# A change to a kernel

A Trainium2 kernel in raw Bass for eight cores. Each change is traced through the code before it is run; then its result is given, and at the end why.

## The inputs

From the reference program:

~~~python
D_MODEL = 1024
BATCH = 4
SEQ = 4096
DEPTH = 1
HGRN_HEADS = 4
HGRN_KEY_DIM = 128
HGRN_VAL_DIM = (D_MODEL // 2) // HGRN_HEADS
HGRN_KEY_WIDTH = HGRN_HEADS * HGRN_KEY_DIM
HGRN_WIDTH = HGRN_HEADS * HGRN_VAL_DIM
CHUNK = 64
POOL_WINDOWS = (2, 4, 8, 16)
POOL_GROUPS = len(POOL_WINDOWS)
POOL_WIDTH = D_MODEL - HGRN_WIDTH
POOL_GROUP_DIM = POOL_WIDTH // POOL_GROUPS
POOL_MAX_W = max(POOL_WINDOWS)
MIX_WIDTH = HGRN_WIDTH + POOL_WIDTH
IN_WIDTH = 2 * HGRN_KEY_WIDTH + 2 * HGRN_WIDTH + POOL_WIDTH
MEM_LEN = 256
XATTN_HEADS = 4
XATTN_HEAD_DIM = D_MODEL // XATTN_HEADS
D_FF = 4 * D_MODEL
EPS = 1e-6
def setup_inputs(seed: int = 0) -> dict:
    key = jax.random.key(seed)
    ks = jax.random.split(key, 24)
    f32 = jnp.float32
    def dense(k, shape, fan_in):
        return jax.random.normal(k, shape, f32) * (fan_in ** -0.5)
    def gain(k, shape):
        return 1.0 + 0.02 * jax.random.normal(k, shape, f32)
    return {
        "x": jax.random.normal(ks[0], (BATCH, SEQ, D_MODEL), f32),
        "mem": jax.random.normal(ks[1], (BATCH, MEM_LEN, D_MODEL), f32),
        "norm_mix_g": gain(ks[2], (DEPTH, D_MODEL)),
        "w_in": dense(ks[3], (DEPTH, D_MODEL, IN_WIDTH), D_MODEL),
        "lb_logits": 0.5 * jax.random.normal(ks[4], (DEPTH + 1, HGRN_KEY_WIDTH), f32),
        "hgrn_norm_g": gain(ks[5], (DEPTH, HGRN_HEADS, HGRN_VAL_DIM)),
        "w_pool": dense(ks[6], (DEPTH, POOL_GROUPS, POOL_GROUP_DIM, POOL_GROUP_DIM), POOL_GROUP_DIM),
        "pool_scale": gain(ks[7], (DEPTH, POOL_WIDTH)),
        "w_out": dense(ks[8], (DEPTH, MIX_WIDTH, D_MODEL), MIX_WIDTH),
        "norm_x_g": gain(ks[9], (DEPTH, D_MODEL)),
        "norm_mem_g": gain(ks[10], (DEPTH, D_MODEL)),
        "w_xq": dense(ks[11], (DEPTH, D_MODEL, XATTN_HEADS, XATTN_HEAD_DIM), D_MODEL),
        "w_xk": dense(ks[12], (DEPTH, D_MODEL, XATTN_HEADS, XATTN_HEAD_DIM), D_MODEL),
        "w_xv": dense(ks[13], (DEPTH, D_MODEL, XATTN_HEADS, XATTN_HEAD_DIM), D_MODEL),
        "w_xo": dense(ks[14], (DEPTH, XATTN_HEADS, XATTN_HEAD_DIM, D_MODEL), D_MODEL),
        "norm_ffn_g": gain(ks[15], (DEPTH, D_MODEL)),
        "w_ff1": dense(ks[16], (DEPTH, D_MODEL, D_FF), D_MODEL),
        "w_ff2": dense(ks[17], (DEPTH, D_FF, D_MODEL), D_FF),
        "final_norm_g": gain(ks[18], (D_MODEL,)),
    }
~~~

## The kernel

This version passes the check below. Parts that the changes do not touch are left out, as marked.

~~~python
import contextlib
import numpy as np
import concourse.bass as bass
import concourse.mybir as mybir
from concourse.bass_utils import run_bass_kernel_spmd
F32 = mybir.dt.float32
BF16 = mybir.dt.bfloat16
AF = mybir.ActivationFunctionType
ALU = mybir.AluOpType
AX = mybir.AxisListType
D = 1024
NTOK = 2048
# ... lines 13 to 15 left out
NORMS = (["P0", "P1", "P2", "P3", "M", "m0", "m1", "m2", "m3"] + [f"X{a}" for a in range(4)]
         + [f"F{a}" for a in range(4)] + [f"Z{a}" for a in range(4)])
NI = {n: i for i, n in enumerate(NORMS)}
SUMMED = ("X1", "X2", "X3", "F0", "F1")
GAIN = {"P": G_MIX, "M": G_MEM, "m": G_MIX, "X": G_X, "F": G_FFN, "Z": G_FIN}
# ... lines 21 to 28 left out
def build_program():
# ... lines 30 to 55 left out
    with es:
        def sb(name, shape, dt):
            return es.enter_context(nc.sbuf_tensor("sb_" + name, list(shape), dt))
        def sem(name):
            return nc.alloc_semaphore(name=name)
# ... lines 61 to 63 left out
        ident = sb("ident", [128, 128], BF16)
# ... lines 65 to 134 left out
        PT = [view(60.5, 8192, BF16, "p (j t) -> p j t", j=8), view(32, 8192, BF16, "p (j t) -> p j t", j=8)]
        pe_f = [view(48 + 4 * i, 4096, F32, "p (h m) -> p h m", h=4) for i in range(2)]
        pn = [view(56 + 2 * i, 2048, BF16, "p (h m) -> p h m", h=4) for i in range(2)]
# ... lines 138 to 157 left out
        psum = es.enter_context(nc.psum_tensor("psum", [128, 8, 512], F32))
        bank = [psum[:, b, :] for b in range(8)]
        bank_bf = [psum[:, b, :].bitcast(BF16) for b in range(8)]
# ... lines 161 to 165 left out
        full = [sem(f"bank_full{b}") for b in range(8)]
# ... lines 167 to 190 left out
        s_nln = sem("norm_ln")
        s_rs = sem("norm_rs")
        s_hT = sem("hT")
        s_th = sem("tanh_f")
        s_ln = sem("log_f")
        s_scan = sem("scan")
        s_ext = sem("extract")
        s_sub = sem("sub")
        s_exs = sem("exp_small")
        s_ed = sem("exp_d")
        s_ec = sem("exp_c")
        s_q = sem("silu_q")
        s_g = sem("silu_g")
        s_qe = sem("qe")
        s_ke = sem("ke")
        s_q2 = sem("q2")
        s_qx = sem("qx")
        s_kx = sem("kx")
        s_kd = sem("kd")
        s_kdT = sem("kdT")
        s_va = sem("v_act")
        s_vd = sem("v_dve")
        s_sT = sem("sT")
        s_stp = sem("state_prefix")
        s_st = sem("state")
        s_sbf = sem("state_bf")
        s_osq = sem("o_sq")
        s_oln = sem("o_ln")
        s_oex = sem("o_rs")
        s_og = sem("o_gate")
        s_mix = sem("mixed")
        s_pb = sem("pbuf")
        s_pw = sem("pool_step")
        s_halo = sem("halo0")
        s_wps = sem("wps")
        s_wfa = sem("w_fold_act")
        s_wfd = sem("w_fold_dve")
        s_res = sem("resid")
        s_kva = sem("kv_act")
        s_kvd = sem("kv_dve")
        s_mx = sem("neg_max")
# ... lines 232 to 238 stand in the diff
            return 16 * m + 8 * (h // 2) + 2 * n + h % 2 + 1
        def hT_n(n, kc=7):
            return 8 * NI[n] + kc + 1
        def res_out(m, dc):
            return 8 * m + dc + 1
        def res_x(a, dc):
            return 32 + 8 * a + dc + 1
        def res_f(c, dc):
            return 64 + 8 * c + dc + 1
        def res_h(half, d2):
            return 64 + 8 * 15 + 4 * half + d2 + 1
        def pool_places():
            at, c = {}, 0
            for m in range(4):
                for g in range(4):
                    c += 1
                    at[m, g, "head"] = c
                for g in range(4):
                    c += g + 1
                    at[m, g, "sum"] = c
                    c += 2 if m == 0 else 1
                    at[m, g, "mean"] = c
                    c += 1
                    at[m, g, "pooled"] = c
                    c += 1
                    at[m, g, "halo"] = c
            return at
        pw = pool_places()
        fills = {}
        n_full = [0] * 8
        emptied = [[] for _ in range(8)]
        place = {}
        def pe_prog(pe):
            ring = {"G": [0, 1, 2], "P": [0, 1, 2, 3, 4, 5], "OB": [3, 4], "ST": [5, 6], "OS": [5, 6, 3, 4],
                    "OUT": [3, 4, 5, 6, 0, 1, 2], "L2": [2], "LO": [5, 6, 3, 4, 2], "L01": [0, 1], "L34": [3, 4], "S": [0, 1, 2, 3],
                    "X": [4, 5, 6], "F0": [0, 1, 2, 3], "F": [0, 1, 2, 3, 4, 5]}
            def take(key, name, *read):
                i = place.get(name, 0)
                place[name] = i + 1
                b = ring[name][i % len(ring[name])]
                for s, n in emptied[b]:
                    pe.wait_ge(s, n)
                emptied[b] = list(read)
                n_full[b] += 1
                fills[key] = (b, n_full[b])
                return b
            def need_hT(n, kc=7):
                pe.wait_ge(s_hT, hT_n(n, kc))
            def sums(n, kc):
# ... lines 288 to 292 left out
                elif n == "P0":
                    pe.wait_ge(s_sq0d if kc % 2 else s_sq0a, kc // 2 + 1)
                elif n == "P1" and kc % 2:
# ... lines 296 to 303 left out
            def proj(key, name, read, w, c0, src):
                b = take(key, name, read)
                for kc in range(8):
                    ins = pe.matmul(bank[b], w[:, kc, c0:c0 + 128], src[:, kc, :], start=(kc == 0), stop=(kc == 7))
                ins.then_inc(full[b], 1)
# ... lines 309 to 314 left out
            def v_proj(T, n, name):
                w = in_w(IN_V)
                b = take(("v", T, n), name, ((s_vd if n % 2 else s_va), 2 * T + n // 2 + 1))
# ... lines 318 to 320 left out
                ins.then_inc(full[b], 1)
# ... lines 322 to 324 left out
            def kd_T(T, p, name):
                b = take(("kdT", T, p), name, (s_kdT, 2 * T + p + 1))
                if T < 4:
                    pe.wait_ge(s_ke, 2 * T + p + 1)
                else:
                    pe.wait_ge(s_kd, 2 * (T - 4) + p + 1)
                for hh in range(2):
                    for n in range(4):
                        lo = 512 * hh + 128 * n
                        ins = pe.transpose(bank_bf[b][:, lo:lo + 128], (kdp[p] if T < 4 else kd)[:, hh, 128 * n:128 * n + 128], ident[:])
                ins.then_inc(full[b], 1)
            def prefix_states(T, p):
                need_v(T)
                pe.wait_ge(s_kdT, 2 * T + p + 1)
                b = take(("pf", T, p), "P", (s_stp, 4 * T + 2 * p + 2))
# ... lines 340 to 344 left out
                ins.then_inc(full[b], 1)
            def f_chunks(T):
                w = in_w(IN_F)
                bb = [take(("f", T, h), "P", (s_th, 4 * T + h + 1)) for h in range(2)]
                for kc in range(8):
                    need_hT(f"P{T}", kc)
                    for h in range(2):
                        ins = pe.matmul(bank[bb[h]], w[:, kc, 128 * h:128 * h + 128], hT[T % 2][:, kc, :], start=(kc == 0),
                                        stop=(kc == 7))
                        if kc == 7:
                            ins.then_inc(full[bb[h]], 1)
# ... lines 356 to 368 left out
            for T in range(1, 4):
# ... lines 370 to 373 left out
                elif T == 3:
# ... lines 375 to 394 left out
            b = take(("halo",), "P", (s_halo, 1))
# ... lines 396 to 399 left out
            ins.then_inc(full[b], 1)
            need_hT("M")
            def kv_proj(nm, w, place0):
                for jp in range(4):
                    if jp % 2 == 0:
                        pe.wait_ge(kv_in[nm][jp // 2], 16)
                    b = take((nm, jp), "P", ((s_kvd if jp % 2 else s_kva), place0 + jp // 2 + 1))
# ... lines 407 to 411 left out
                    ins.then_inc(full[b], 1)
# ... lines 413 to 421 left out
            def fold_attention():
# ... lines 423 to 426 left out
                for i in range(8):
                    h, mc = divmod(i, 2)
                    for half in range(2):
                        b = take(("VO", i, half), "P", ((s_kvd if half else s_kva), 4 + i + 1))
                        for e in range(2):
                            ins = pe.matmul(bank[b], vT[:, 2 * h + e, 128 * mc:128 * mc + 128], xo_w[half][:, 2 * h + e, :],
                                            start=(e == 0), stop=(e == 1))
                        ins.then_inc(full[b], 1)
                for dc in range(8):
                    if dc % 4 == 0:
                        pe.wait_ge(kv_in["xq"][dc // 4], 16)
                    for hp in range(2):
                        b = take(("A", dc, hp), "P", ((s_kvd if hp else s_kva), 12 + dc + 1))
# ... lines 440 to 445 left out
                        ins.then_inc(full[b], 1)
            def p_proj(m):
                w = in_w(IN_P)
                src = hT[m % 2]
                bb = [take(("p", m, g), "G", (s_pb, 4 * m + g + 1)) for g in range(3)]
                for kc in range(8):
                    need_hT(f"m{m}", kc)
                    for g in range(3):
                        ins = pe.matmul(bank[bb[g]], w[:, kc, 128 * g:128 * g + 128], src[:, kc, :], start=(kc == 0),
                                        stop=(kc == 7))
                        if kc == 7:
                            ins.then_inc(full[bb[g]], 1)
                proj(("p", m, 3), "G", (s_pb, 4 * m + 4), w, 384, src)
            def scores(m, h, name):
                b = take(("sc", m, h), name, (s_sT, 4 * m + h + 1))
                pe.wait_ge(s_ke, 2 * (4 + m) + h // 2 + 1)
                pe.wait_ge(s_qe, 4 * m + h + 1)
# ... lines 463 to 468 left out
                ins.then_inc(full[b], 1)
            def updates(m, p):
# ... lines 471 to 473 left out
                for hh in range(2):
                    h = 2 * p + hh
                    b = take(("st", m, h), "ST", (s_st, st_n(m, h, 3)))
# ... lines 477 to 479 left out
                    ins.then_inc(full[b], 1)
            def chain(m, p, name="OB"):
                ob = [take(("ob", m, 2 * p + hh), name, (s_og, 4 * m + 2 * p + hh + 1), (s_osq, 4 * m + 2 * p + hh + 1))
# ... lines 483 to 485 left out
                for n in range(4):
                    lo = 128 * n
                    for hh in range(2):
# ... lines 489 to 494 left out
                        if n == 3:
                            ins.then_inc(full[ob[hh]], 1)
            def o_sums(m, p):
                for hh in range(2):
                    h = 2 * p + hh
                    b = take(("os", m, h), "OS", (s_mix, 4 * m + h + 1))
                    pe.wait_ge(s_osq, 4 * m + h + 1)
                    pe.matmul(bank[b], ones[:], osq[:, hh, :], start=True, stop=True).then_inc(full[b], 1)
            def fold():
# ... lines 504 to 506 left out
                for g in range(4):
                    for half in range(2):
                        b = take(("wf", half, g), "G", ((s_wfd if half else s_wfa), g + 1))
                        pe.matmul(bank[b], wps[:, g, :], wreg[:, OUT0 + half, 4 + g, :], start=True,
                                  stop=True).then_inc(full[b], 1)
            def out_proj(m, dc, name):
                b = take(("out", m, dc), name, (s_res, res_out(m, dc)))
# ... lines 514 to 525 left out
                ins.then_inc(full[b], 1)
            def body(i):
                m = i - 1
                T = 4 + i
                nxt = f"m{i + 1}" if i < 3 else "X0"
# ... lines 531 to 555 left out
                chain(m, 0)
                head("q", 0)
                sums(nxt, 0)
                head("q", 1)
                sums(nxt, 1)
                kd_T(4 + m, 1, "G")
                scores(m, 2, "G")
                scores(m, 3, "G")
                head("q", 2)
                sums(nxt, 2)
                head("q", 3)
                sums(nxt, 3)
                updates(m, 1)
                head("g", 0)
                sums(nxt, 4)
                head("g", 1)
                sums(nxt, 5)
                if i == 1:
                    fold()
                chain(m, 1)
                o_sums(m, 0)
                head("g", 2)
                sums(nxt, 6)
                head("g", 3)
                sums(nxt, 7)
                o_sums(m, 1)
                for n in range(4):
                    v_proj(T, n, "G")
                if i < 3:
                    p_proj(i + 1)
                for dc in range(8):
                    out_proj(m, dc, "OUT")
            p_proj(0)
            for i in range(4):
                body(i)
            def att_scores(a, n, name, pairs=(0, 1)):
                need_hT(f"X{a}")
                pe.wait_ge(a_in, 16)
                k = 4 * a + n
                for hp in pairs:
                    b = take(("S", a, n, hp), name, (s_p, 4 * k + 2 * hp + 2))
                    for kc in range(8):
# ... lines 598 to 614 stand in the diff
                                    stop=(j == 7))
                ins.then_inc(full[b], 1)
            kd_T(7, 0, "L2")
            scores(3, 0, "L01")
            scores(3, 1, "L01")
            updates(3, 0)
            att_scores(0, 0, "L34")
            chain(3, 0, "L01")
            kd_T(7, 1, "L2")
            scores(3, 2, "ST")
# ... lines 625 to 640 stand in the diff
            def ff1(c, fc, name):
                q, a = divmod(c, 4)
                need_hT(f"F{a}")
                u = FFI["1", q, fc // 4]
                pe.wait_ge(ff_in[u], 16)
                proj(("ff1", c, fc), name, (s_relu, 8 * c + fc + 1), ffw[FFW[u][3]], 128 * (fc % 4), hf[a])
            def ff2(c, dc):
                q = c // 4
                u = FFI["2", q, dc // 4]
                pe.wait_ge(ff_in[u], 16)
                w = ffw[FFW[u][3]]
                b = take(("ff2", c, dc), "F", (s_res, res_f(c, dc)))
                for fc in range(8):
                    pe.wait_ge(s_u, 8 * c + fc + 1)
                    ins = pe.matmul(bank[b], w[:, fc, 128 * (dc % 4):128 * (dc % 4) + 128], uT[c % 2][:, fc, :],
                                    start=(fc == 0), stop=(fc == 7))
                ins.then_inc(full[b], 1)
# ... lines 658 to 680 stand in the diff
            for c in range(16):
                if c < 15:
                    for fc in range(8):
                        ff1(c + 1, fc, "F")
                        if c < 2:
                            sums(f"F{c + 2}", fc)
                if c < 15:
                    for dc in range(8):
                        ff2(c, dc)
                        if c > 12 and dc < 4:
                            sums(f"Z{c - 13}", 2 * dc)
                            sums(f"Z{c - 13}", 2 * dc + 1)
            def ff2_half(half, d2):
                b = take(("ff2h", half, d2), "F", (s_res, res_h(half, d2)))
                u = FFI["2", 3, d2 // 2]
                pe.wait_ge(ff_in[u], 16)
                w = ffw[FFW[u][3]]
                for j in range(2):
                    c0 = 128 * ((2 * d2 + j) % 4)
                    for fc in range(8):
                        pe.wait_ge(s_u, 8 * 15 + fc + 1)
                        ins = pe.matmul(bank[b][:, 256 * j:256 * j + 256], w[:, fc, c0:c0 + 128],
                                        uT[1][:, fc, 256 * half:256 * half + 256], start=(fc == 0), stop=(fc == 7))
                ins.then_inc(full[b], 1)
            def sums_half(half, d2):
                if d2 == 0:
                    need_hT(("Z1", "Z2")[half])
                pe.wait_ge(s_sqz, 24 + 4 * half + d2 + 1)
                for j in range(2):
                    ins = pe.matmul(bank[6 + half][:, 0:256], ones[:],
                                    sq[d2 % 2][:, 256 * j:256 * j + 256], start=(d2 == 0 and j == 0),
                                    stop=(d2 == 3 and j == 1))
                ins.then_inc(s_sum, 1)
            for d2 in range(4):
                ff2_half(0, d2)
                for kc in ((0, 1), (2, 3, 4), (5, 6, 7), ())[d2]:
                    sums("Z2", kc)
            for d2 in range(4):
                ff2_half(1, d2)
                sums_half(0, d2)
            for d2 in range(4):
                sums_half(1, d2)
        def act_prog(a):
            def wait_full(key):
                b, n = fills[key]
                a.wait_ge(full[b], n)
                return b
# ... lines 728 to 735 left out
            def tanh_f(T, h):
                if T >= 2:
                    a.wait_ge(s_ke, 2 * (T - 2 if T <= 4 else T - 1) + h // 2 + 1)
                b = wait_full(("f", T, h))
                a.activation(out=th_of(T)[:, h, :], in_=bank[b], func=AF.Tanh, scale=0.5).then_inc(s_th, 1)
            def ln_f(T, p):
                for h in (2 * p, 2 * p + 1):
# ... lines 743 to 746 left out
                    else:
                        a.wait_ge(s_scan, 4 * 4)
                        if T > 4:
                            a.wait_ge(s_qe, 4 * (T - 4) + h - 1)
                    a.activation(out=lb_of(T - 4, p)[:, h % 2, :], in_=th_of(T)[:, h, :], func=AF.Ln, scale=lsc[h],
                                 bias=lbi[h]).then_inc(s_ln, 1)
            def copy_v(T, n):
# ... lines 754 to 756 left out
                elif T:
                    wait_full(("ob", T - 5, 3))
                a.copy(vtok[:, n, :], bank[b]).then_inc(s_va, 1)
            def kdT_copy(T, p):
# ... lines 761 to 764 left out
                a.copy(kdT.rearrange("p h n k -> p (h n k)"), bank_bf[b]).then_inc(s_kdT, 1)
# ... lines 766 to 811 left out
            a.copy(halo[:].rearrange("p g t -> p (g t)"), bank[b][:, 0:64]).then_inc(s_halo, 1)
            def flat(ap, jp):
                return ap[:, 2 * jp:2 * jp + 2, :].rearrange("p j m -> p (j m)")
            for jp in (0, 2):
                b = wait_full(("xk", jp))
                a.copy(flat(kT, jp), bank[b]).then_inc(s_kva, 1)
            kdT_copy(3, 0)
            rs("m0")
            for jp in (0, 2):
                b = wait_full(("xv", jp))
                a.copy(flat(vT, jp), bank[b]).then_inc(s_kva, 1)
# ... lines 823 to 837 left out
            def copy_p(m, gs):
                for g in gs:
# ... lines 840 to 842 left out
                    else:
                        a.wait_ge(s_ke, 8)
                    a.copy(pbuf[g][:, 16:528], bank[b]).then_inc(s_pb, 1)
            def states_bf(m, p, n):
                for hh in range(2):
# ... lines 848 to 850 left out
                    elif m > 0:
# ... lines 852 to 857 left out
                    a.copy(sbf[:, hh, n, :], Sst[:, n % 2, h, :]).then_inc(s_sbf, 1)
            def o_square(m, p):
                for hh in range(2):
# ... lines 861 to 864 left out
                    elif m:
# ... lines 866 to 882 left out
            def silu_q(i, h):
                b = wait_full(("q", i, h))
                if i:
                    a.wait_ge(s_qe, 4 * (i - 1) + h + 1)
# ... lines 887 to 908 left out
            for i in range(1, 4):
                m = i - 1
                T = 4 + i
                nxt = f"m{i + 1}" if i < 3 else "X0"
# ... lines 913 to 930 left out
                for n in range(1, 4):
                    states_bf(m, 1, n)
                silu_g(i, 1)
                if i == 1:
                    for g in range(4):
                        b = wait_full(("wf", 0, g))
                        a.copy(wreg[:, OUT0, 4 + g, :], bank[b]).then_inc(s_wfa, 1)
                o_square(m, 1)
                silu_g(i, 2)
                silu_g(i, 3)
                if i == 3:
                    o_rms(m)
                else:
                    rs(nxt)
                copy_v(T, 0)
                ln_f(T, 0)
                copy_v(T, 2)
                if i == 3:
                    rs(nxt)
                else:
                    o_rms(m)
                if i < 3:
                    copy_p(i + 1, range(3))
                exps(i, 0)
                if i < 3:
                    copy_p(i + 1, (3,))
                ln_f(T, 1)
                exps(i, 1)
            def att_exp(at, n):
                k = 4 * at + n
                r = k % 2
                a.wait_ge(s_mx, k + 1)
                if at == 0 and n == 0:
                    for g in range(4):
                        a.wait_ge(s_pw, pw[3, g, "halo"])
                for h in range(4):
                    b = wait_full(("S", at, n, h // 2))
                    a.activation(out=pe_f[r][:, h, :], in_=bank[b][:, 256 * (h % 2):256 * (h % 2) + 256], func=AF.Exp,
                                 bias=stat[:, r, h:h + 1], accum_out=stat[:, r, 4 + h:5 + h]).then_inc(s_p, 1)
            def att_norm(at, n):
                k = 4 * at + n
# ... lines 972 to 990 stand in the diff
            att_exp(0, 0)
            o_square(3, 0)
            kdT_copy(7, 1)
            states_bf(3, 1, 0)
            att_norm(0, 0)
# ... lines 996 to 1026 stand in the diff
                b = wait_full(("ff1", c, fc))
                if i >= 3:
                    a.wait_ge(s_u, i - 2)
                a.activation(out=rtmp[i % 3], in_=bank[b], func=AF.Relu).then_inc(s_relu, 1)
            def final_squares(at):
                n = f"Z{at}"
                for kc in range(8):
                    a.wait_ge(s_res, res_f(12 + at, kc))
                    a.wait_ge(s_sum, 8 * NI[n] + kc - 1)
                    a.activation(out=sq[kc % 2], in_=xt[:, XSLOT[XT[at]], kc, :], func=AF.Square).then_inc(s_sqz, 1)
            for fc in range(8):
                if fc == 4:
                    rs("F1")
                relu(0, fc)
            for c in range(16):
                if c < 15:
                    for fc in range(8):
                        relu(c + 1, fc)
                if c < 2:
                    rs(f"F{c + 2}")
                if c > 12:
                    final_squares(c - 13)
                    rs(f"Z{c - 13}")
            for half in range(2):
                lo, hi = 256 * half, 256 * half + 256
                for d2 in range(4):
                    a.wait_ge(s_res, res_h(half, d2))
                    a.wait_ge(s_sum, 8 * NI["Z3"] + 4 * half + d2 - 1)
                    a.activation(out=sq[d2 % 2].rearrange("p (k t) -> p k t", k=2),
                                 in_=xt[:, XSLOT[XT[3]], 2 * d2:2 * d2 + 2, lo:hi], func=AF.Square).then_inc(s_sqz, 1)
                acc = bank[6 + half][:, 0:256]
                a.wait_ge(s_sum, 8 * NI["Z3"] + 4 * half + 4)
                a.activation(out=acc, in_=acc, func=AF.Ln, scale=1.0 / D, bias=EPS).then_inc(s_nln, 1)
                a.wait_ge(s_nln, NI["Z3"] + half + 1)
                a.activation(out=acc, in_=acc, func=AF.Exp, scale=-0.5).then_inc(s_rs, 1)
        def dve_prog(v):
            def wait_full(key):
                b, n = fills[key]
                v.wait_ge(full[b], n)
                return b
            def norm(n, src, dst, kcs=range(8)):
                w = 256 if n == "M" else 512
# ... lines 1069 to 1072 left out
            def copy_v(T, n):
# ... lines 1074 to 1076 left out
                elif T:
# ... lines 1078 to 1091 left out
            def scans_prefix(T, p):
                if T:
                    v.wait_ge(s_ke, 2 * (T - 1) + p + 1)
# ... lines 1095 to 1112 left out
            def kd_prefix(T, p):
# ... lines 1114 to 1118 left out
                ins.then_inc(s_ke, 1)
# ... lines 1120 to 1167 left out
            def mask_scores(m, h):
# ... lines 1169 to 1171 left out
                elif m:
# ... lines 1173 to 1180 left out
            def states(m, p):
                v.wait_ge(s_exs, 2 * (4 + m) + p + 1)
                for n in range(4):
                    for h in (2 * p, 2 * p + 1):
# ... lines 1185 to 1188 left out
                        elif m:
# ... lines 1190 to 1196 left out
            def o_gate(m, p):
                for h in (2 * p, 2 * p + 1):
# ... lines 1199 to 1201 left out
                    if h < 2:
                        v.wait_ge(s_ke, 2 * (4 + m) + 2)
# ... lines 1204 to 1219 left out
            def scan(i, h):
                v.wait_ge(s_ln, 4 * (4 + i) + h + 1)
                v.wait_ge(s_ke, 2 * (4 + i) + h // 2)
# ... lines 1223 to 1242 left out
            def mult_qe(i, h):
# ... lines 1244 to 1248 left out
                v.scalar_tensor_tensor(qe[:, h, :], qs[:, h, :], cq[h], lb_of(i, h // 2)[:, h % 2, :], ALU.mult,
                                       ALU.mult).then_inc(s_qe, 1)
            def mult_ke(i, p):
                v.wait_ge(s_ed, 2 * (4 + i) + p + 1)
                v.scalar_tensor_tensor(ke[:, 2 * p:2 * p + 2, :], th[:, 2 * p:2 * p + 2, :], -1.0, Db, ALU.add,
                                       ALU.mult).then_inc(s_ke, 1)
            def mult_kx(i, p):
                v.wait_ge(s_exs, 2 * (4 + i) + p + 1)
                v.wait_ge(s_ke, 2 * (4 + i) + p + 1)
# ... lines 1258 to 1279 left out
            for i in range(1, 4):
                m = i - 1
                T = 4 + i
                nxt = f"m{i + 1}" if i < 3 else "X0"
# ... lines 1284 to 1344 left out
            def att_max(a, n):
                k = 4 * a + n
                b, _ = fills["S", a, n, 0]
                wait_full(("S", a, n, 0))
                wait_full(("S", a, n, 1))
                if k >= 2:
                    v.wait_ge(s_p, 4 * (k - 2) + 4)
                v.tensor_reduce(out=stat[:, k % 2, 0:4],
                                in_=psum[:, b:b + 2, :].rearrange("p b (h m) -> p (b h) m", h=2), axis=AX.X, op=ALU.max,
                                negate=True).then_inc(s_mx, 1)
            def att_rden(a, n):
                k = 4 * a + n
                v.wait_ge(s_p, 4 * k + 4)
                if k >= 2:
                    v.wait_ge(s_pn, 4 * (k - 2) + 4)
                v.reciprocal(stat[:, k % 2, 8:12], stat[:, k % 2, 4:8]).then_inc(s_rd, 1)
            states(3, 0)
            att_max(0, 0)
# ... lines 1363 to 1366 left out
            att_max(0, 1)
# ... lines 1368 to 1372 left out
            att_max(0, 2)
            x = xt[:, MSLOT[3]]
            x1 = xt[:, XSLOT[XT[1]]]
            norm("X1", x1, hq[1], (0, 1))
            resid(("out", 3, 0), x, 0)
            att_rden(0, 2)
            resid(("out", 3, 1), x, 1)
            norm("X1", x1, hq[1], (2, 3))
            resid(("out", 3, 2), x, 2)
            norm("X1", x1, hq[1], (4, 5))
            resid(("out", 3, 3), x, 3)
            norm("X1", x1, hq[1], (6, 7))
            att_max(0, 3)
            resid(("out", 3, 4), x, 4)
            resid(("out", 3, 5), x, 5)
            att_rden(0, 3)
            resid(("out", 3, 6), x, 6)
            resid(("out", 3, 7), x, 7)
            def att_resid(a, dc):
                if a == 3 and dc % 2 == 0:
                    v.wait_ge(x_in[3][dc // 2], 16)
                resid(("X4", a, dc), xt[:, XSLOT[XT[a]]], dc)
            def norm_x(a, kcs):
                if kcs[0] == 0:
                    wait_full(("S", a - 2, 3, 1))
                norm(f"X{a}", xt[:, XSLOT[XT[a]]], hq[a % 2], kcs)
            def norm_f(a, kcs=range(8)):
                norm(f"F{a}", xt[:, XSLOT[XT[a]]], hf[a], kcs)
            def norm_next(a, kcs):
                if a < 2:
                    norm_x(a + 2, kcs)
                else:
                    norm_f(0, kcs)
            for a in range(4):
                if a < 3:
                    att_max(a + 1, 0)
                    att_resid(a, 0)
                    att_rden(a + 1, 0)
                    att_resid(a, 1)
                    norm_next(a, (0, 1, 2, 3))
                    att_max(a + 1, 1)
                    att_resid(a, 2)
                    norm_next(a, (4, 5))
                    att_rden(a + 1, 1)
                    att_resid(a, 3)
                    norm_next(a, (6, 7))
# ... lines 1419 to 1426 stand in the diff
                else:
                    for dc in range(8):
                        if dc == 4:
                            norm_f(1)
                        att_resid(3, dc)
            def final(a, kcs=range(8)):
                x = xt[:, XSLOT[XT[a]]]
                norm(f"Z{a}", x, x, kcs)
            def final_half(half):
                x = xt[:, XSLOT[XT[3]]]
                lo, hi = 256 * half, 256 * half + 256
                v.wait_ge(s_rs, NI["Z3"] + half + 1)
                for kc in range(8):
                    v.scalar_tensor_tensor(x[:, kc, lo:hi], x[:, kc, lo:hi], gcol("Z3", kc), bank[6 + half][:, 0:256], ALU.mult,
                                           ALU.mult).then_inc(s_hT, 1)
            def resid_half(half, d2):
                b = wait_full(("ff2h", half, d2))
                xa = xt[:, XSLOT[XT[3]], 2 * d2:2 * d2 + 2, 256 * half:256 * half + 256]
                v.tensor_tensor(xa, xa, bank[b].rearrange("p (k t) -> p k t", k=2), ALU.add).then_inc(s_res, 1)
            for c in range(16):
                if c < 2:
                    norm_f(c + 2)
                if c < 15:
                    for dc in range(8):
                        resid(("ff2", c, dc), xt[:, XSLOT[XT[c % 4]]], dc)
                        if c > 12 and dc == 4:
                            final(c - 13)
            for d2 in range(4):
                resid_half(0, d2)
            final(2, (0, 1, 2, 3))
            resid_half(1, 0)
            final(2, (4, 5))
            resid_half(1, 1)
            final(2, (6, 7))
            resid_half(1, 2)
            resid_half(1, 3)
            final_half(0)
            final_half(1)
        def pool_prog(p):
            def wait_full(key):
                b, n = fills[key]
                p.wait_ge(full[b], n)
# ... lines 1469 to 1525 left out
            p.dma_start(out=ident[:], in_=cst_d[:, 0:128]).then_inc(cb_in[0], 16)
# ... lines 1527 to 1543 left out
            def windows(m, gs):
# ... lines 1545 to 1547 left out
                if gs[0] == 0:
                    for g in range(4):
                        if m == 0:
                            p.wait_ge(s_halo, 1)
                            p.wait_ge(s_scan, 16)
                            p.wait_ge(s_ke, 8)
# ... lines 1554 to 1577 left out
            def decayed_q(m, pr):
                q = qe[:, 2 * pr:2 * pr + 2, :].rearrange("p h (n j) -> p (h n) j", n=8)
                q4 = qe[:, 2 * pr:2 * pr + 2, :].rearrange("p h (n c j) -> p (h n) c j", n=4, c=2)
                p.wait_ge(s_qe, 4 * m + 2 * pr + 2)
# ... lines 1582 to 1589 left out
            def kd_of(m, pr):
                p.wait_ge(s_ke, 2 * (4 + m) + pr + 1)
# ... lines 1592 to 1597 left out
            def after_resid(a):
                def ready(kc):
                    if a == 3 and kc % 2 == 0:
                        p.wait_ge(x_in[3][kc // 2], 16)
                    elif a < 3:
                        p.wait_ge(s_res, res_out(XT[a], kc))
                return ready
            def after_att(a):
                def ready(kc):
                    p.wait_ge(s_res, res_x(a, kc))
                return ready
            def xa(a):
                return xt[:, XSLOT[XT[a]]]
            for i in range(4):
                if i:
                    kd_of(i - 1, 1)
                    decayed_q(i - 1, 1)
                def next_squares(kcs):
                    if i < 3:
                        squares(f"m{i + 1}", xt[:, MSLOT[i + 1]], loaded(MSLOT[i + 1], (2, 3, 3)[i]), kcs)
                    else:
                        squares("X0", xa(0), after_resid(0), kcs)
                next_squares((0, 1))
                if i == 1:
                    wait_full(("VO", 7, 1))
                    for half in range(2):
                        p.dma_start(out=wreg[:, OUT0 + half], in_=w_out_d[half]).then_inc(wo_in[half], 16)
                windows(i, (0,))
                next_squares((2, 3))
                windows(i, (1,))
                next_squares(range(4, 8))
                windows(i, (2, 3))
                kd_of(i, 0)
                decayed_q(i, 0)
            wait_full(("v", 7, 3))
            load_ff(0)
            kd_of(3, 1)
            decayed_q(3, 1)
            squares_sum("X1", xa(1), after_resid(1))
            squares_sum("X2", xa(2), after_resid(2))
            wait_full(("out", 3, 7))
            load_ff(1)
            load_ff(2)
            squares_sum("X3", xa(3), after_resid(3))
            squares_sum("F0", xa(0), after_att(0))
            squares_sum("F1", xa(1), after_att(1))
            wait_full(("S", 3, 3, 1))
            load_ff(3)
# ... lines 1646 to 1652 stand in the diff
                    i = 8 * c + fc
                    p.wait_ge(s_relu, i + 1)
                    if c >= 2 and fc == 0:
                        wait_full(("ff2", c - 2, 7))
                    r = rtmp[i % 3]
                    p.tensor_tensor(uT[c % 2][:, fc, :], r, r, ALU.mult).then_inc(s_u, 1)
            square_u(0)
            wait_full(("X4", 3, 7))
            for i in (7, 8, 9):
                load_ff(i)
            for c in range(15):
                if c < 2:
                    squares(f"F{c + 2}", xa(c + 2), after_att(c + 2))
                square_u(c + 1)
                if c == 3:
                    wait_full(("ff1", 3, 7))
                    wait_full(("ff2", 3, 7))
                    for i in (10, 11, 12, 13):
                        load_ff(i)
                if c == 7:
                    wait_full(("ff1", 7, 7))
                    for i in (14, 15):
                        load_ff(i)
        def sp_prog(s):
            def wait_full(key):
                b, n = fills[key]
                s.wait_ge(full[b], n)
            def load_x(src, tile, slot):
                for c in range(4):
                    s.dma_start(out=xt[:, slot, 2 * c:2 * c + 2, :], in_=src[tile][:, 2 * c:2 * c + 2, :]).then_inc(x_in[slot][c], 16)
            s.dma_start(out=gains[:], in_=gains_d[:, :]).then_inc(c_in[0], 16)
            s.dma_start(out=lbl[:], in_=lbl_d[:, :]).then_inc(c_in[1], 16)
            load_x(xp_d, 0, 0)
            s.dma_start(out=gno[:], in_=gno_d[:, :]).then_inc(c_in[2], 16)
            s.dma_start(out=psc[:], in_=psc_d[:, :]).then_inc(c_in[3], 16)
            s.dma_start(out=icnt[:].rearrange("p g t -> p (g t)"), in_=icnt_d[:, :]).then_inc(c_in[4], 16)
            s.wait_ge(w_half[IN_F][0], 16)
            load_x(xp_d, 1, 1)
            s.wait_ge(w_half[IN_V][0], 16)
            load_x(xp_d, 2, 2)
            s.wait_ge(s_hT, hT_n("P0"))
            load_x(xp_d, 3, 0)
            s.dma_start(out=memT, in_=mem_d).then_inc(m_in, 16)
            s.wait_ge(s_hT, hT_n("P1"))
            load_x(x_d, 0, MSLOT[0])
            s.wait_ge(s_hT, hT_n("P2"))
            load_x(x_d, 1, MSLOT[1])
            for i in range(8):
                s.wait_ge(s_kva, 4 + 2 * i + 2)
                s.wait_ge(s_kvd, 4 + 2 * i + 2)
                dst = vo_d if i < 4 else a_d
                s.dma_start(out=dst[:, 2048 * (i % 4):2048 * (i % 4) + 2048],
                            in_=stage[i % 2].rearrange("p d c -> p (d c)")).then_inc(st_out[i % 2], 16)
            s.dma_start(out=wst.rearrange("p g c -> p (g c)"), in_=w_pool_d).then_inc(wp_in, 16)
            load_x(x_d, 2, MSLOT[2])
            for c in range(4):
                s.wait_ge(s_res, res_out(0, 2 * c + 1))
                s.dma_start(out=xs_d[:, 2 * c:2 * c + 2, :], in_=xt[:, MSLOT[0], 2 * c:2 * c + 2, :]).then_inc(xs_out[c], 16)
            for c in range(4):
                s.wait_ge(xs_out[c], 16)
                s.dma_start(out=xt[:, MSLOT[3], 2 * c:2 * c + 2, :], in_=x_d[3][:, 2 * c:2 * c + 2, :]).then_inc(x_in[MSLOT[3]][c], 16)
            wait_full(("f", 7, 3))
            s.wait_ge(st_out[0], 64)
            s.wait_ge(st_out[1], 64)
# ... lines 1717 to 1725 stand in the diff
                    s.dma_start(out=y_d[XT[a]][:, 2 * c:2 * c + 2, :],
                                in_=xt[:, XSLOT[XT[a]], 2 * c:2 * c + 2, :]).then_inc(y_out[c], 16)
            for half in range(2):
                lo, hi = 256 * half, 256 * half + 256
                for c in range(2):
                    s.wait_ge(s_hT, 8 * NI["Z3"] + 8 * half + 4 * c + 4)
                    s.dma_start(out=y_d[XT[3]][:, 4 * c:4 * c + 4, lo:hi],
                                in_=xt[:, XSLOT[XT[3]], 4 * c:4 * c + 4, lo:hi]).then_inc(y_out[c], 16)
            for c in range(4):
                s.wait_ge(y_out[c], 80 if c < 2 else 48)
        with nc.Block() as block:
            @block.tensor
            def _(e):
                pe_prog(e)
            @block.scalar
            def _(e):
                act_prog(e)
            @block.vector
            def _(e):
                dve_prog(e)
            @block.gpsimd
            def _(e):
                pool_prog(e)
            @block.sync
            def _(e):
                sp_prog(e)
    return nc
_CACHE = {}
def _constants():
    ident = np.eye(128, dtype=np.float32)
    s = np.arange(128)[:, None]
    t = np.arange(128)[None, :]
    m = (t >= s).astype(np.float32)
    scan = np.ones((128, 512), np.float32)
    scan[:, ::128] = 0.0
    return np.ascontiguousarray(np.concatenate([ident, m, scan], axis=1))
def kernel(x, mem, norm_mix_g, w_in, lb_logits, hgrn_norm_g, w_pool, pool_scale, w_out,
           norm_x_g, norm_mem_g, w_xq, w_xk, w_xv, w_xo, norm_ffn_g, w_ff1, w_ff2, final_norm_g):
    f32 = np.float32
    x = np.asarray(x, f32)
    mem = np.asarray(mem, f32)
# ... lines 1767 to 1796 left out
    for core in range(8):
        b, half = divmod(core, 2)
# ... lines 1799 to 1807 left out
    for core in range(8):
        b, half = divmod(core, 2)
# ... lines 1810 to 1812 left out
~~~

## The check

Each version is built for the chip and then run in the instruction-level simulator with its race detector on. The run must end, and the outputs must be finite and agree with the reference within bounds. A version can fail by a data race, a semaphore race, a deadlock, NaN or inf, wrong values, a read of memory that it has not written, or a refusal by the build. The simulator fills memory that was never written with NaN and refuses most reads of bytes that still belong to an earlier tile.

## Change 1, to the kernel above

~~~diff
--- before.py
+++ after.py
@@ -232,7 +232,7 @@
         s_p = sem("probs")
         s_rd = sem("rden")
         s_pn = sem("probs_n")
-        s_pt = sem("probs_T")
+        s_pt = [sem(f"probs_T{i}") for i in range(4)]
         s_relu = sem("relu")
         s_u = sem("u")
         def st_n(m, h, n):
@@ -598,17 +598,10 @@
                         ins = pe.matmul(bank[b], hq[a % 2][:, kc, 128 * n:128 * n + 128], A1[:, kc, 512 * hp:512 * hp + 512],
                                         start=(kc == 0), stop=(kc == 7))
                     ins.then_inc(full[b], 1)
-            def att_T(a, n, name):
-                k = 4 * a + n
-                b = take(("T", a, n), name, (s_pt, k + 1))
-                for j in range(8):
-                    h, mc = divmod(j, 2)
-                    pe.wait_ge(s_pn, 4 * k + h + 1)
-                    ins = pe.transpose(bank_bf[b][:, 128 * j:128 * j + 128], pn[k % 2][:, h, 128 * mc:128 * mc + 128], ident[:])
-                ins.then_inc(full[b], 1)
             def att_out(a, dc):
                 b = take(("X4", a, dc), "X", (s_res, res_x(a, dc)))
-                pe.wait_ge(s_pt, 4 * a + 4)
+                for n in range(4):
+                    pe.wait_ge(s_pt[n], 128 * a + 128)
                 pe.wait_ge(vo_in, 16)
                 for j in range(8):
                     ins = pe.matmul(bank[b], VO1[:, j, 128 * dc:128 * dc + 128], PT[a % 2][:, j, :], start=(j == 0),
@@ -625,16 +618,13 @@
             scores(3, 3, "ST")
             att_scores(0, 1, "L34")
             updates(3, 1)
-            att_T(0, 0, "L2")
             chain(3, 1, "L01")
             o_sums(3, 0)
-            att_T(0, 1, "L2")
             o_sums(3, 1)
             sums_one("X1")
             att_scores(0, 2, "L01")
             for dc in range(4):
                 out_proj(3, dc, "LO")
-            att_T(0, 2, "LO")
             att_scores(0, 3, "L01")
             for dc in range(4, 8):
                 out_proj(3, dc, "LO")
@@ -658,23 +648,21 @@
             for a in range(4):
                 nxt = ("X2", "X3", "F0", "F1")[a]
                 if a < 3:
-                    att_scores(a + 1, 0, "S", (0,))
-                    att_T(a, 3, "X")
-                    att_scores(a + 1, 0, "S", (1,))
-                    for piece in ("X0", "X1", "S1", "X2", "T0", "X3", "S2", "X4", "T1", "X5", "S3", "X6", "T2", "X7"):
+                    att_scores(a + 1, 0, "S")
+                    for piece in ("X0", "X1", "S1", "X2", "X3", "S2", "X4", "S3", "X5", "X6", "X7"):
                         k = int(piece[1])
                         if piece[0] == "S":
                             att_scores(a + 1, k, "S")
-                        elif piece[0] == "T":
-                            att_T(a + 1, k, "X")
                         else:
                             att_out(a, k)
                         if piece == "X1":
                             sums_one(nxt)
                 else:
-                    att_T(3, 3, "X")
+                    ff1(0, 0, "F0")
+                    ff1(0, 1, "F0")
                     for k in range(8):
-                        ff1(0, k, "F0")
+                        if k < 6:
+                            ff1(0, k + 2, "F0")
                         att_out(3, k)
                         if k == 1:
                             sums_one(nxt)
@@ -972,19 +960,10 @@
                 r = k % 2
                 a.wait_ge(s_rd, k + 1)
                 if k >= 2:
-                    wait_full(("T", (k - 2) // 4, (k - 2) % 4))
+                    a.wait_ge(s_pt[(k - 2) % 4], 128 * ((k - 2) // 4) + 128)
                 for h in range(4):
                     a.activation(out=pn[r][:, h, :], in_=pe_f[r][:, h, :], func=AF.Copy,
                                  scale=stat[:, r, 8 + h:9 + h]).then_inc(s_pn, 1)
-            def att_T(at, n):
-                b = wait_full(("T", at, n))
-                if at >= 2:
-                    wait_full(("X4", at - 2, 7))
-                else:
-                    a.wait_ge(s_ke, 2 * 7 + 2)
-                    a.wait_ge(s_qe, 16)
-                a.copy(PT[at % 2][:, :, 128 * n:128 * n + 128],
-                       bank_bf[b].rearrange("p (j t) -> p j t", j=8)).then_inc(s_pt, 1)
             kdT_copy(7, 0)
             for n in range(4):
                 states_bf(3, 0, n)
@@ -996,31 +975,24 @@
             att_exp(0, 1)
             for n in range(1, 4):
                 states_bf(3, 1, n)
-            att_T(0, 0)
             o_square(3, 1)
             att_norm(0, 1)
             o_rms(3)
-            att_T(0, 1)
             rs("X1")
             att_exp(0, 2)
             att_norm(0, 2)
-            att_T(0, 2)
             att_exp(0, 3)
             att_norm(0, 3)
             for at in range(4):
-                att_T(at, 3)
                 if at < 3:
                     att_exp(at + 1, 0)
                     att_norm(at + 1, 0)
                     rs(("X2", "X3", "F0")[at])
                     att_exp(at + 1, 1)
-                    att_T(at + 1, 0)
                     att_norm(at + 1, 1)
                     att_exp(at + 1, 2)
-                    att_T(at + 1, 1)
                     att_norm(at + 1, 2)
                     att_exp(at + 1, 3)
-                    att_T(at + 1, 2)
                     att_norm(at + 1, 3)
             def relu(c, fc):
                 i = 8 * c + fc
@@ -1419,8 +1391,8 @@
                     att_max(a + 1, 2)
                     att_resid(a, 4)
                     att_rden(a + 1, 2)
+                    att_max(a + 1, 3)
                     att_resid(a, 5)
-                    att_max(a + 1, 3)
                     att_resid(a, 6)
                     att_rden(a + 1, 3)
                     att_resid(a, 7)
@@ -1646,7 +1618,7 @@
             load_ff(4)
             wait_full(("X4", 2, 7))
             load_ff(5)
-            wait_full(("T", 3, 3))
+            p.wait_ge(s_pt[3], 512)
             load_ff(6)
             def square_u(c):
                 for fc in range(8):
@@ -1717,9 +1689,28 @@
             s.dma_start(out=wreg[:, 0:2].rearrange("p u k c -> p (u k c)"), in_=a_d).then_inc(a_in, 16)
             wait_full(("g", 3, 3))
             s.dma_start(out=wreg[:, 2:4].rearrange("p u k c -> p (u k c)"), in_=vo_d).then_inc(vo_in, 16)
+            def transposes(a, n):
+                k = 4 * a + n
+                if n == 0:
+                    if a >= 2:
+                        wait_full(("X4", a - 2, 7))
+                    else:
+                        s.wait_ge(s_ke, 2 * 7 + 2)
+                        s.wait_ge(s_qe, 16)
+                for j in range(8):
+                    h, mc = divmod(j, 2)
+                    s.wait_ge(s_pn, 4 * k + h + 1)
+                    s.dma_start_transpose(out=PT[a % 2][:, j, 128 * n:128 * n + 128],
+                                          in_=pn[k % 2][:, h, 128 * mc:128 * mc + 128]).then_inc(s_pt[n], 16)
+            for n in range(3):
+                transposes(0, n)
             wait_full(("out", 3, 7))
             for c in range(4):
                 s.dma_start(out=xt[:, 3, 2 * c:2 * c + 2, :], in_=xs_d[:, 2 * c:2 * c + 2, :]).then_inc(x_in[3][c], 16)
+            transposes(0, 3)
+            for a in range(1, 4):
+                for n in range(4):
+                    transposes(a, n)
             for a in range(3):
                 for c in range(4):
                     s.wait_ge(s_hT, hT_n(f"Z{a}", 2 * c + 1))
~~~

### Trace

1. The hunks, in order.
- `s_pt` becomes four semaphores, `s_pt[0..3]`.
- PE `att_T` is removed. `att_out` now waits `s_pt[n] >= 128*a+128` for all four n.
- The PE schedule loses its `att_T` calls (rings L2, LO, X). The loop pieces are reordered, and `ff1(0,0)` and `ff1(0,1)` lead the last trip.
- ACT `att_T` (the copy into PT) is removed. `att_norm` waits on `s_pt` instead of T's bank.
- DVE: `att_max(a+1,3)` moves ahead of `att_resid(a,5)`.
- Pool: the wait before `load_ff(6)` becomes `s_pt[3] >= 512`.
- SP: `transposes(a,n)` issues eight DMA transposes from pn to PT, each adding 16 to `s_pt[n]`.

2. Operand legality. Each transpose takes `pn[k % 2][:, h, 128*mc:...]`, 128 by 128 in BF16, and writes SBUF. The Trainium skill's DMA page asks for a 2-byte dtype, a partition count that is a multiple of 16, 32-byte alignment, an SBUF destination and an SP or ACT queue. PT[0] starts at 60.5 KiB = 61952 = 32·1936, and its steps are 1024·j + 256·n bytes. pn starts at 56 or 58 KiB with steps of 512·h + 256·mc. All are aligned. The printed transposing DMAs are all on SP, so there is one stream. The operands are legal.

3. Data layout. The old `att_T` put block j = 2h+mc at columns 128j of the bank, and the copy moved it to `PT[:, j, 128n:]`. The new code writes the transpose of the same pn block to `PT[a%2][:, j, 128*n:128*n+128]`. j covers 0..7 and n covers 0..3, so PT is fully written before `att_out`. The values are the same.

4. Semaphore counts. Eight DMAs of 16 give 128 per (a, n), so after tile a the value is 128(a+1), which the waits name. Could tile a+1's increments meet tile a's wait early? `transposes(a+1,n)` waits `s_pn` of k+4, and `att_norm(k+4)` follows `att_norm(k+2)` on ACT, which waited for `s_pt[n] >= 128a+128`. All of tile a's increments have therefore landed before tile a+1's are issued. For k=5, `att_norm(5)` waits `s_pt[3] >= 128`. For k=15 it waits `s_pt[1] >= 512`. Splitting into four semaphores is what keeps neighbouring n apart.

5. Reuse of pn. `att_norm(k)` overwrites `pn[k%2]`, last read by the transposes of k-2. It waits for `s_pt[(k-2)%4]` at its full count, so those DMAs have completed. The read after the write is held by `s.wait_ge(s_pn, 4 * k + h + 1)`: 1 for k=0, h=0 and 64 for k=15, h=3.

6. Reuse of PT. For a >= 2, n=0 waits `("X4", a-2, 7)`, the last matmul reading that PT. n=1..3 are issued later on the same in-order sequencer. For a < 2, the `s_ke >= 16` and `s_qe >= 16` waits of the old copy are kept. `att_out` waits for all four counts.

7. Waits lost by ACT. The old `att_T(0,0)` waited s_ke 16 and s_qe 16 before `att_norm(0,1)` wrote `pn[1]`. Does that write lose its cover? `att_norm(0,1)` waits `s_rd >= 2` from DVE. The printed producers of s_ke and s_qe for these tiles, `mult_ke` and `mult_qe`, are DVE code, called before `states(3,0)` as far as the partial listing shows. `att_exp(0,0)` still waits `s_pw`. That order carries over.

8. Banks. Ring LO is [5,6,3,4,2]. out(3,0..3) take 5,6,3,4 and out(3,4..7) now take 2,5,6,3. Each `take` waits on what empties the bank, so the shift is safe. L01 is unchanged: `att_scores(0,2)` and `(0,3)` each take 0,1. Ring S takes eight banks per trip: 0,1 then 2,3, repeating. So `psum[:, b:b + 2, :]` still covers a pair.

9. Deadlock, first trip. SP blocks in `transposes(0,0..2)` before `wait_full(("out", 3, 7))`. `transposes(0,2)` needs `att_norm(0,2)`, then `att_rden(0,2)`, then `att_exp(0,2)`, then `att_scores(0,2)`, which PE issues before out_proj(3,0). `att_rden(0,2)` on DVE waits behind only `resid(("out",3,0))` and norm X1. No printed step needs the later x_in[3] load sooner. `transposes(0,3)` follows out(3,7), which needs no attention output.

10. Middle trip, a=1. PE runs S0, X0, X1, S1, X2, X3, S2, X4, S3, X5. DVE runs max 0, X0, X1, max 1, X2, X3, max 2, X4, max 3, X5. These agree, which explains the DVE move. S2 takes banks 0,1 after `att_exp(2,0)`. `rs("X3")` needs sums_one after X1, which is already issued. `transposes(2,0)` needs X4(0,7), which is earlier.

11. Last trip. `ff1(0,0)` and `ff1(0,1)` need hT of F0, which DVE finishes in the a=2 block. `ff1(0,4)` reuses bank 0 after relu(0,0). relu(0,3) needs s_u 1, so Pool must pass `s_pt[3] >= 512`, which depends on `att_norm(3,3)` and SP, not on att_out(3). sums_one("F1") follows att_out(3,1), ahead of `rs("F1")` at fc=4. No cycle forms.

12. `load_ff(6)`. Old T(3,3) full implied T(3,2) was done, since PE completes in order. Does `s_pt[3] >= 512` imply `transposes(3,2)` (k=14, pn[0]) completed? Completion is not FIFO per issuing engine, as the skill's DMA page says, and no later `att_norm` waits `s_pt[2] >= 512`. Whether bytes of pn[0] could still be in use is left open here. It matters only if load 6's slot or `uT` overlaps 56 to 58 KiB. If the slot is `pe_f` (48 to 56 KiB), whose readers ended with `s_pn`, it is safe. The lines that place the slots are left out.

13. `rtmp`. relu(0,0) formerly followed ACT's wait for T(3,3). Now it waits only for ff1(0,0), while transposes of k=14 and 15 may be reading pn. An overlap would race, but the placement of `rtmp` is also left out.

14. Weighing. Counts, layout, banks and queue orders close on printed lines. The riskiest new access is the DMA read of pn at the end. Earlier reuse is closed by `a.wait_ge(s_pt[(k - 2) % 4], ...)`, but the last two tiles are closed only if FFN buffers lie elsewhere. No printed line shows an overlap, so a pass is forecast, with a data race as the alternative.

Verdict before the run: it passes the check (chance of passing: 62 in 100).

### Result

The version passed the check. It also gave the right result on a Trainium2 chip.

## Why change 1 passed

A near version failed with a semaphore race:

~~~text
SemaphoreRace: Activation (I-8760) waits for semaphore $234 probs_T0 >= 128, which can be met by SP (I-12310) (incremented it to 16), SP (I-12312) (incremented it to 32), SP (I-12314) (incremented it to 48), SP (I-12316) (incremented it to 64), SP (I-12318) (incremented it to 80), SP (I-12320) (incremented it to 96), SP (I-12322) (incremented it to 112), SP (I-12324) (incremented it to 128) and also by SP (I-12326) (incremented it to 144), SP (I-12328) (incremented it to 160), SP (I-12330) (incremented it to 176), SP (I-12332) (incremented it to 192), SP (I-12334) (incremented it to 208), SP (I-12336) (incremented it to 224), SP (I-12338) (incremented it to 240), SP (I-12340) (incremented it [cut]
~~~

From that version to this one:

~~~diff
--- before.py
+++ after.py
@@ -601,5 +601,6 @@
             def att_out(a, dc):
                 b = take(("X4", a, dc), "X", (s_res, res_x(a, dc)))
-                pe.wait_ge(s_pt[a], 512)
+                for n in range(4):
+                    pe.wait_ge(s_pt[n], 128 * a + 128)
                 pe.wait_ge(vo_in, 16)
                 for j in range(8):
@@ -960,5 +961,5 @@
                 a.wait_ge(s_rd, k + 1)
                 if k >= 2:
-                    a.wait_ge(s_pt[(k - 2) // 4], 128 * ((k - 2) % 4) + 128)
+                    a.wait_ge(s_pt[(k - 2) % 4], 128 * ((k - 2) // 4) + 128)
                 for h in range(4):
                     a.activation(out=pn[r][:, h, :], in_=pe_f[r][:, h, :], func=AF.Copy,
@@ -1701,5 +1702,5 @@
                     s.wait_ge(s_pn, 4 * k + h + 1)
                     s.dma_start_transpose(out=PT[a % 2][:, j, 128 * n:128 * n + 128],
-                                          in_=pn[k % 2][:, h, 128 * mc:128 * mc + 128]).then_inc(s_pt[a], 16)
+                                          in_=pn[k % 2][:, h, 128 * mc:128 * mc + 128]).then_inc(s_pt[n], 16)
             for n in range(3):
                 transposes(0, n)
~~~

The place most easily broken is the reuse of pn. `att_norm(k)` rewrites `pn[k % 2]` and must know that the eight transposes of k-2 have all read it. The version keeps this right with `.then_inc(s_pt[n], 16)` and `a.wait_ge(s_pt[(k - 2) % 4], 128 * ((k - 2) // 4) + 128)`. One group adds 8·16 = 128 to its semaphore. The next group on that semaphore, k+4, waits for `s_pn` from `att_norm(k+4)`, which follows `att_norm(k+2)` on ACT, the instruction that waited for group k's full count. So only the intended increments can meet the wait.

The near version incremented `s_pt[a]`, so four groups shared one semaphore. SP issues `transposes(0,1)` once `s_pn` allows, with no wait for `transposes(0,0)` to complete. The message shows it: the ACT wait for `probs_T0 >= 128` can be met by I-12310 to I-12324 (16 to 128) and also by I-12326 and later (144 upward).

The rule is in the message, and the Trainium skill's DMA page gives the chip side: with two DMAs in flight on one semaphore, a later one's early engine completions can fill the count, so each in-flight slot needs its own semaphore. No chip run of the near version is shown.

The trace in hindsight. Step 4 decided it: it found the chain from `att_norm(k+2)` to `att_norm(k+4)` and said the four-way split keeps neighbouring n apart. Its sentence "All of tile a's increments have therefore landed before tile a+1's are issued" does not follow from that chain, which covers each `s_pt[n]` alone: `s_pt[3]` is first waited for on ACT by `att_norm(5)`, after `att_norm(4)` has released `transposes(1,0)`. The conclusion still stands by another path. `att_norm(4 * (a + 1))` waits for `att_rden(a + 1, 0)`, which DVE runs after `att_resid(a, 0)`; that needs the result of `att_out(a, 0)`, which waited for all four counts.

Step 7 rested on left-out DVE lines. Steps 12 and 13 left slot placement open. The simulator reported no race there, so under its detector those accesses do not conflict or are ordered.

To carry over. When DMAs replace copies made by a compute engine, check for each completion wait that no later DMA group on the same semaphore can be issued before the full count that the wait names has landed; split the semaphore by in-flight group where it can.
